# Reordering the vector engine's post-norm sums after the second block's attention output projection, with fewer filler matmuls before the residual is turned

A Trainium2 kernel in raw Bass, reviewed for correctness before it was run.

## The reference

~~~python
import math
import jax, jax.numpy as jnp
from jax import lax
import numpy as np
D_MODEL = 1024
BATCH = 1
SEQ = 256
DEPTH = 1
GRID_W = 64
HEAD_DIM = 64
NA_HEADS = 8
NA_KH_MAX = 8
NA_KW = 16
NA_WIDTH = NA_HEADS * HEAD_DIM
SWA_Q_HEADS = 8
SWA_KV_HEADS = 2
SWA_WINDOW = 128
SWA_BLOCK = 128
SWA_Q_WIDTH = SWA_Q_HEADS * HEAD_DIM
SWA_KV_WIDTH = SWA_KV_HEADS * HEAD_DIM
ROPE_THETA = 500000.0
ROPE_DIM = HEAD_DIM // 4
D_FF = 4 * D_MODEL
IN_WIDTH = 3 * NA_WIDTH + SWA_Q_WIDTH + 2 * SWA_KV_WIDTH + 2 * D_MODEL
IN_SPLITS = [
    NA_WIDTH,
    2 * NA_WIDTH,
    3 * NA_WIDTH,
    3 * NA_WIDTH + SWA_Q_WIDTH,
    3 * NA_WIDTH + SWA_Q_WIDTH + SWA_KV_WIDTH,
    3 * NA_WIDTH + SWA_Q_WIDTH + 2 * SWA_KV_WIDTH,
    3 * NA_WIDTH + SWA_Q_WIDTH + 2 * SWA_KV_WIDTH + D_MODEL,
]
DEEPNORM_ALPHA = (2.0 * DEPTH) ** 0.25
DEEPNORM_BETA = (8.0 * DEPTH) ** -0.25
LN_EPS = 1e-5
MASK_VALUE = -1e30
def layer_norm(x, g, b):
    xf = x.astype(jnp.float32)
    mu = jnp.mean(xf, axis=-1, keepdims=True)
    xc = xf - mu
    var = jnp.mean(xc * xc, axis=-1, keepdims=True)
    y = xc * lax.rsqrt(var + LN_EPS) * g.astype(jnp.float32) + b.astype(jnp.float32)
    return y.astype(x.dtype)
def partial_rotary(x, pos):
    half = ROPE_DIM // 2
    inv_freq = jnp.power(ROPE_THETA, -jnp.arange(0, ROPE_DIM, 2, dtype=jnp.float32) / ROPE_DIM)
    ang = pos.astype(jnp.float32)[:, None] * inv_freq[None, :]
    cos = jnp.cos(ang)[:, None, :]
    sin = jnp.sin(ang)[:, None, :]
    xr = x[..., :ROPE_DIM].astype(jnp.float32)
    x1, x2 = xr[..., :half], xr[..., half:]
    rot = jnp.concatenate([x1 * cos - x2 * sin, x2 * cos + x1 * sin], axis=-1)
    return jnp.concatenate([rot.astype(x.dtype), x[..., ROPE_DIM:]], axis=-1)
def neighbourhood_attention(q, k, v, rpb):
    B, S, H, Dh = q.shape
    rows = S // GRID_W
    kh = min(NA_KH_MAX, rows)
    kw = NA_KW
    qg = q.reshape(B, rows, GRID_W, H, Dh)
    kg = k.reshape(B, rows, GRID_W, H, Dh)
    vg = v.reshape(B, rows, GRID_W, H, Dh)
    cols = jnp.arange(GRID_W)
    col_start = jnp.clip(cols - kw // 2, 0, GRID_W - kw)
    col_idx = col_start[:, None] + jnp.arange(kw)[None, :]
    dc = col_idx - cols[:, None]
    scale = Dh ** -0.5
    def one_row(r):
        rs = jnp.clip(r - kh // 2, 0, rows - kh)
        kr = lax.dynamic_slice_in_dim(kg, rs, kh, axis=1)
        vr = lax.dynamic_slice_in_dim(vg, rs, kh, axis=1)
        kn = kr[:, :, col_idx]
        vn = vr[:, :, col_idx]
        qr = lax.dynamic_index_in_dim(qg, r, axis=1, keepdims=False)
        s = jnp.einsum('bwhd,bkwjhd->bhwkj', qr, kn).astype(jnp.float32) * scale
        dr = rs + jnp.arange(kh) - r
        bias = rpb[:, (dr + NA_KH_MAX - 1)[None, :, None], (dc + kw - 1)[:, None, :]]
        s = s + bias.astype(jnp.float32)[None]
        p = jax.nn.softmax(s.reshape(B, H, GRID_W, kh * kw), axis=-1)
        p = p.reshape(B, H, GRID_W, kh, kw).astype(v.dtype)
        return jnp.einsum('bhwkj,bkwjhd->bwhd', p, vn)
    out = lax.map(one_row, jnp.arange(rows))
    return jnp.moveaxis(out, 0, 1).reshape(B, S, H * Dh)
def windowed_gqa_with_sink(q, k, v, sink):
    B, S, Hq, Dh = q.shape
    G = k.shape[2]
    rep = Hq // G
    blk = SWA_BLOCK
    nb = S // blk
    qb = q.reshape(B, nb, blk, G, rep, Dh)
    pad = ((0, 0), (blk, blk), (0, 0), (0, 0))
    kp = jnp.pad(k, pad).reshape(B, nb + 2, blk, G, Dh)
    vp = jnp.pad(v, pad).reshape(B, nb + 2, blk, G, Dh)
    kb = jnp.concatenate([kp[:, :-2], kp[:, 1:-1], kp[:, 2:]], axis=2)
    vb = jnp.concatenate([vp[:, :-2], vp[:, 1:-1], vp[:, 2:]], axis=2)
    s = jnp.einsum('bnqgrd,bnkgd->bngrqk', qb, kb).astype(jnp.float32) * (Dh ** -0.5)
    qpos = jnp.arange(nb)[:, None] * blk + jnp.arange(blk)[None, :]
    kpos = jnp.arange(nb)[:, None] * blk - blk + jnp.arange(3 * blk)[None, :]
    rel = kpos[:, None, :] - qpos[:, :, None]
    valid = (jnp.abs(rel) <= SWA_WINDOW) & (kpos[:, None, :] >= 0) & (kpos[:, None, :] < S)
    s = jnp.where(valid[None, :, None, None], s, MASK_VALUE)
    sink_l = sink.astype(jnp.float32).reshape(1, 1, G, rep, 1, 1)
    m = jnp.maximum(jnp.max(s, axis=-1, keepdims=True), sink_l)
    e = jnp.exp(s - m)
    p = e / (jnp.sum(e, axis=-1, keepdims=True) + jnp.exp(sink_l - m))
    o = jnp.einsum('bngrqk,bnkgd->bnqgrd', p.astype(v.dtype), vb)
    return o.reshape(B, S, Hq * Dh)
def first_inputs(seed: int = 0) -> dict:
    key = jax.random.key(seed)
    ks = jax.random.split(key, 24)
    f32 = jnp.float32
    beta = DEEPNORM_BETA
    def nrm(k, shape, scale):
        return jax.random.normal(k, shape, f32) * scale
    col_scale = jnp.concatenate([
        jnp.ones((2 * NA_WIDTH,), f32), jnp.full((NA_WIDTH,), beta, f32),
        jnp.ones((SWA_Q_WIDTH + SWA_KV_WIDTH,), f32), jnp.full((SWA_KV_WIDTH,), beta, f32),
        jnp.ones((2 * D_MODEL,), f32)])
    w_in = nrm(ks[1], (DEPTH, D_MODEL, IN_WIDTH), D_MODEL ** -0.5) * col_scale
    return {
        "x": jax.random.normal(ks[0], (BATCH, SEQ, D_MODEL), f32),
        "ln0_g": 1.0 + nrm(ks[2], (D_MODEL,), 0.05),
        "ln0_b": nrm(ks[3], (D_MODEL,), 0.02),
        "w_in": w_in,
        "b_in": nrm(ks[4], (DEPTH, IN_WIDTH), 0.02),
        "na_rpb": nrm(ks[5], (DEPTH, NA_HEADS, 2 * NA_KH_MAX - 1, 2 * NA_KW - 1), 0.1),
        "swa_sink": nrm(ks[6], (DEPTH, SWA_Q_HEADS), 0.5),
        "w_branch_na": nrm(ks[7], (DEPTH, NA_WIDTH, D_MODEL), NA_WIDTH ** -0.5 * beta),
        "w_branch_swa": nrm(ks[8], (DEPTH, SWA_Q_WIDTH, D_MODEL), SWA_Q_WIDTH ** -0.5 * beta),
        "w_out": nrm(ks[9], (DEPTH, D_MODEL, D_MODEL), D_MODEL ** -0.5 * beta),
        "b_out": nrm(ks[10], (DEPTH, D_MODEL), 0.02),
        "ln1_g": 1.0 + nrm(ks[11], (DEPTH, D_MODEL), 0.05),
        "ln1_b": nrm(ks[12], (DEPTH, D_MODEL), 0.02),
        "w_ff1": nrm(ks[13], (DEPTH, D_MODEL, D_FF), D_MODEL ** -0.5 * beta),
        "b_ff1": nrm(ks[14], (DEPTH, D_FF), 0.02),
        "w_ff2": nrm(ks[15], (DEPTH, D_FF, D_MODEL), D_FF ** -0.5 * beta),
        "b_ff2": nrm(ks[16], (DEPTH, D_MODEL), 0.02),
        "ln2_g": 1.0 + nrm(ks[17], (DEPTH, D_MODEL), 0.05),
        "ln2_b": nrm(ks[18], (DEPTH, D_MODEL), 0.02),
    }
def first_block(x, ln0_g, ln0_b, w_in, b_in, na_rpb, swa_sink, w_branch_na, w_branch_swa,
              w_out, b_out, ln1_g, ln1_b, w_ff1, b_ff1, w_ff2, b_ff2, ln2_g, ln2_b):
    B, S, _ = x.shape
    pos = jnp.arange(S)
    h = layer_norm(x, ln0_g, ln0_b)
    for l in range(DEPTH):
        proj = h @ w_in[l] + b_in[l]
        qa, ka, va, qb, kb, vb, ga, gb = jnp.split(proj, IN_SPLITS, axis=-1)
        qa = qa.reshape(B, S, NA_HEADS, HEAD_DIM)
        ka = ka.reshape(B, S, NA_HEADS, HEAD_DIM)
        va = va.reshape(B, S, NA_HEADS, HEAD_DIM)
        qb = partial_rotary(qb.reshape(B, S, SWA_Q_HEADS, HEAD_DIM), pos)
        kb = partial_rotary(kb.reshape(B, S, SWA_KV_HEADS, HEAD_DIM), pos)
        vb = vb.reshape(B, S, SWA_KV_HEADS, HEAD_DIM)
        y_na = neighbourhood_attention(qa, ka, va, na_rpb[l]) @ w_branch_na[l]
        y_swa = windowed_gqa_with_sink(qb, kb, vb, swa_sink[l]) @ w_branch_swa[l]
        mixed = jax.nn.sigmoid(ga) * y_na + jax.nn.sigmoid(gb) * y_swa
        attn_out = mixed @ w_out[l] + b_out[l]
        h = layer_norm(DEEPNORM_ALPHA * h + attn_out, ln1_g[l], ln1_b[l])
        u = jnp.square(jax.nn.relu(h @ w_ff1[l] + b_ff1[l]))
        ffn_out = u @ w_ff2[l] + b_ff2[l]
        h = layer_norm(DEEPNORM_ALPHA * h + ffn_out, ln2_g[l], ln2_b[l])
    return h
DEPTH_2 = 2
N_A = DEPTH_2 // 2
N_B = DEPTH_2 - N_A
POOL_WINDOWS = (2, 4, 8, 16)
N_POOL_GROUPS = len(POOL_WINDOWS)
GROUP_CH = D_MODEL // N_POOL_GROUPS
N_Q_HEADS = D_MODEL // HEAD_DIM
N_KV_HEADS = 4
Q_PER_KV = N_Q_HEADS // N_KV_HEADS
WINDOW = 128
BLOCK = 128
ROPE_THETA_2 = 10000.0
ATTN_SCALE = 1.0 / math.sqrt(HEAD_DIM)
NEG_INF = -1e30
D_FF_2 = 2816
CONV_WIDTH = 3
RMS_EPS = 1e-6
def rms_norm(x, g):
    xf = x.astype(jnp.float32)
    y = xf * lax.rsqrt(jnp.mean(xf * xf, axis=-1, keepdims=True) + RMS_EPS)
    return (y * g.astype(jnp.float32)).astype(x.dtype)
def pool_mixer(h, w_pool, scale):
    B, S, D = h.shape
    hf = h.astype(jnp.float32)
    csum = jnp.concatenate([jnp.zeros((B, 1, D), jnp.float32), jnp.cumsum(hf, axis=1)], axis=1)
    t = jnp.arange(1, S + 1)
    diffs = []
    for gi, w in enumerate(POOL_WINDOWS):
        sl = slice(gi * GROUP_CH, (gi + 1) * GROUP_CH)
        lo = jnp.maximum(t - w, 0)
        cnt = jnp.minimum(t, w).astype(jnp.float32)
        mean = (csum[:, 1:, sl] - csum[:, lo, sl]) / cnt[None, :, None]
        diffs.append(mean - hf[..., sl])
    d = jnp.stack(diffs, axis=2).astype(h.dtype)
    y = jnp.einsum('bsgc,gcd->bsgd', d, w_pool).reshape(B, S, D)
    return y * scale
def conv_glu_ffn(h, w_in, conv_w, conv_b, w_out):
    S = h.shape[1]
    u = h @ w_in
    up = jnp.pad(u, ((0, 0), (CONV_WIDTH - 1, 0), (0, 0)))
    u = sum(conv_w[k] * up[:, k:k + S] for k in range(CONV_WIDTH)) + conv_b
    gate, val = jnp.split(u, 2, axis=-1)
    return (jax.nn.gelu(gate, approximate=True) * val) @ w_out
def rope(x, cos, sin):
    xf = x.astype(jnp.float32)
    x1, x2 = jnp.split(xf, 2, axis=-1)
    return jnp.concatenate([x1 * cos - x2 * sin, x2 * cos + x1 * sin], axis=-1).astype(x.dtype)
def rope_tables(positions):
    inv_freq = 1.0 / (ROPE_THETA_2 ** (jnp.arange(0, HEAD_DIM, 2, dtype=jnp.float32) / HEAD_DIM))
    ang = positions.astype(jnp.float32)[..., None] * inv_freq
    return jnp.cos(ang)[:, :, None, :], jnp.sin(ang)[:, :, None, :]
def band_blocks(t):
    B, S = t.shape[:2]
    nb = S // BLOCK
    tb = t.reshape(B, nb, BLOCK, N_KV_HEADS, HEAD_DIM)
    prev = jnp.pad(tb, ((0, 0), (1, 0), (0, 0), (0, 0), (0, 0)))[:, :-1]
    return jnp.concatenate([prev, tb], axis=2).astype(jnp.float32)
def swa_sink_attention(q, kk, vv, sinks):
    B, S = q.shape[:2]
    nb = S // BLOCK
    qb = q.reshape(B, nb, BLOCK, N_KV_HEADS, Q_PER_KV, HEAD_DIM).astype(jnp.float32) * ATTN_SCALE
    s = jnp.einsum('bnqhgd,bnkhd->bnhgqk', qb, kk)
    qi = jnp.arange(BLOCK)[:, None]
    kj = jnp.arange(2 * BLOCK)[None, :]
    rel = BLOCK + qi - kj
    blk = jnp.arange(nb)[:, None, None]
    valid = (rel >= 0) & (rel < WINDOW) & (blk * BLOCK + kj - BLOCK >= 0)
    s = jnp.where(valid[None, :, None, None], s, NEG_INF)
    sink = sinks.astype(jnp.float32).reshape(N_KV_HEADS, Q_PER_KV)[None, None, :, :, None, None]
    m = jnp.maximum(jnp.max(s, axis=-1, keepdims=True), sink)
    p = jnp.exp(s - m)
    denom = jnp.sum(p, axis=-1) + jnp.exp(sink - m)[..., 0]
    o = jnp.einsum('bnhgqk,bnkhd->bnhgqd', p, vv) / denom[..., None]
    o = o.transpose(0, 1, 4, 2, 3, 5).reshape(B, S, N_Q_HEADS * HEAD_DIM)
    return o.astype(q.dtype)
def second_inputs(seed: int = 0) -> dict:
    key = jax.random.key(seed)
    ks = jax.random.split(key, 20)
    f32 = jnp.float32
    D, F = D_MODEL, D_FF_2
    HQD, HKVD = N_Q_HEADS * HEAD_DIM, N_KV_HEADS * HEAD_DIM
    def gain(k, shape):
        return 1.0 + 0.05 * jax.random.normal(k, shape, f32)
    x = jax.random.normal(ks[0], (BATCH, SEQ, D), f32)
    positions = jnp.broadcast_to(jnp.arange(SEQ, dtype=jnp.int32)[None, :], (BATCH, SEQ))
    return {
        "x": x,
        "positions": positions,
        "mix_pre_g": gain(ks[1], (DEPTH_2, D)),
        "mix_post_g": gain(ks[2], (DEPTH_2, D)),
        "pool_w": jax.random.normal(ks[3], (N_A, N_POOL_GROUPS, GROUP_CH, GROUP_CH), f32) * GROUP_CH ** -0.5,
        "pool_scale": 1.0 + 0.1 * jax.random.normal(ks[4], (N_A, D), f32),
        "kv_norm_g": gain(ks[5], (D,)),
        "w_kv": jax.random.normal(ks[6], (D, 2 * HKVD), f32) * D ** -0.5,
        "w_q": jax.random.normal(ks[7], (N_B, D, HQD), f32) * D ** -0.5,
        "w_o": jax.random.normal(ks[8], (N_B, HQD, D), f32) * HQD ** -0.5,
        "sinks": jax.random.normal(ks[9], (N_B, N_Q_HEADS), f32),
        "ffn_pre_g": gain(ks[10], (DEPTH_2, D)),
        "ffn_post_g": gain(ks[11], (DEPTH_2, D)),
        "ffn_w_in": jax.random.normal(ks[12], (DEPTH_2, D, 2 * F), f32) * D ** -0.5,
        "ffn_conv_w": jax.random.normal(ks[13], (DEPTH_2, CONV_WIDTH, 2 * F), f32) * CONV_WIDTH ** -0.5,
        "ffn_conv_b": 0.01 * jax.random.normal(ks[14], (DEPTH_2, 2 * F), f32),
        "ffn_w_out": jax.random.normal(ks[15], (DEPTH_2, F, D), f32) * F ** -0.5,
    }
def second_block(x, positions, mix_pre_g, mix_post_g, pool_w, pool_scale, kv_norm_g, w_kv,
              w_q, w_o, sinks, ffn_pre_g, ffn_post_g, ffn_w_in, ffn_conv_w, ffn_conv_b, ffn_w_out):
    B, S, D = x.shape
    cos, sin = rope_tables(positions)
    kk = vv = None
    for layer in range(DEPTH_2):
        h = rms_norm(x, mix_pre_g[layer])
        if layer < N_A:
            m = pool_mixer(h, pool_w[layer], pool_scale[layer])
        else:
            if layer == N_A:
                hkv = rms_norm(x, kv_norm_g)
                kv = (hkv @ w_kv).reshape(B, S, 2, N_KV_HEADS, HEAD_DIM)
                k_shared = rope(kv[:, :, 0], cos, sin)
                kk, vv = band_blocks(k_shared), band_blocks(kv[:, :, 1])
            j = layer - N_A
            q = rope((h @ w_q[j]).reshape(B, S, N_Q_HEADS, HEAD_DIM), cos, sin)
            m = swa_sink_attention(q, kk, vv, sinks[j]) @ w_o[j]
        x = x + rms_norm(m, mix_post_g[layer])
        f = conv_glu_ffn(rms_norm(x, ffn_pre_g[layer]), ffn_w_in[layer], ffn_conv_w[layer],
                         ffn_conv_b[layer], ffn_w_out[layer])
        x = x + rms_norm(f, ffn_post_g[layer])
    return x
def setup_inputs(seed=0):
    out = dict(first_inputs(seed))
    for name, value in second_inputs(seed + 1).items():
        if name != "x":
            out[name + "_2"] = value
    return out
def reference(
    x, ln0_g, ln0_b, w_in, b_in, na_rpb, swa_sink, w_branch_na, w_branch_swa, w_out, b_out,
    ln1_g, ln1_b, w_ff1, b_ff1, w_ff2, b_ff2, ln2_g, ln2_b, positions_2, mix_pre_g_2,
    mix_post_g_2, pool_w_2, pool_scale_2, kv_norm_g_2, w_kv_2, w_q_2, w_o_2, sinks_2,
    ffn_pre_g_2, ffn_post_g_2, ffn_w_in_2, ffn_conv_w_2, ffn_conv_b_2, ffn_w_out_2,
):
    x = first_block(
        x, ln0_g, ln0_b, w_in, b_in, na_rpb, swa_sink, w_branch_na, w_branch_swa, w_out, b_out,
        ln1_g, ln1_b, w_ff1, b_ff1, w_ff2, b_ff2, ln2_g, ln2_b,
    )
    return second_block(
        x, positions_2, mix_pre_g_2, mix_post_g_2, pool_w_2, pool_scale_2, kv_norm_g_2, w_kv_2,
        w_q_2, w_o_2, sinks_2, ffn_pre_g_2, ffn_post_g_2, ffn_w_in_2, ffn_conv_w_2,
        ffn_conv_b_2, ffn_w_out_2,
    )
_drawn_inputs = setup_inputs
def setup_inputs(seed=0):
    import zlib
    import numpy as np
    out = dict(_drawn_inputs(seed))
    spreads = {}
    factors = {'b_in': 6.442,
     'na_rpb': 8.0,
     'swa_sink': 8.0,
     'w_branch_swa': 2.695,
     'b_ff1': 3.956,
     'sinks_2': 3.289,
     'ffn_conv_b_2': 3.724}
    for name, (base, spread) in spreads.items():
        noise = np.random.default_rng([zlib.crc32(name.encode()), seed]).standard_normal(out[name].shape)
        drawn = base * np.exp(spread * noise) if base else spread * noise
        out[name] = __import__('jax').numpy.asarray(drawn.astype(out[name].dtype))
    for name, factor in factors.items():
        out[name] = (out[name] * factor).astype(out[name].dtype)
    return out
~~~

## The kernel before

This version passed the check below.

Parts that the change does not touch are left out, as marked.

~~~python
from contextlib import ExitStack
import numpy as np
import concourse.bass as bass
from concourse import mybir
F32 = mybir.dt.float32
F32R = mybir.dt.float32r
BF16 = mybir.dt.bfloat16
I32 = mybir.dt.int32
ALU = mybir.AluOpType
ACT = mybir.ActivationFunctionType
AX_X = mybir.AxisListType.X
P = 128
T = 256
TT = T // P
D = 1024
DC = D // P
HD = 64
HEADS_NA = 8
HEADS_SWA = 8
HEADS_2 = 16
GRID_W = 64
GRID_ROWS = T // GRID_W
KW = 16
F1 = 4096
F2 = 2816
ALPHA = float(2.0 ** 0.25)
LN_EPS = 1e-5
RMS_EPS = 1e-6
MASKED = -1e30
SCALE = float(HD) ** -0.5
POOL_WINDOWS = (2, 4, 8, 16)
BAND0 = P + POOL_WINDOWS[-1]
BAND_W = BAND0 + P
UNIT = 2048
UC = UNIT // DC
WIDE = UNIT // 2
RING = 3
U_QKV = 0
U_GATE = U_QKV + 9
U_BRANCH = U_GATE + 8
U_WOUT = U_BRANCH + 4
U_FF = U_WOUT + 4
PAIRS1 = F1 // (2 * P)
U_POOL = U_FF + 2 * PAIRS1
U_GLU0 = U_POOL + 1
PAIRS2 = F2 // (2 * P)
U_KV = U_GLU0 + 3 * PAIRS2
U_Q = U_KV + 2
U_WO = U_Q + 4
U_GLU1 = U_WO + 4
N_UNITS = U_GLU1 + 3 * PAIRS2
SWAPS = {U_BRANCH + 1: U_BRANCH + 2, U_BRANCH + 2: U_BRANCH + 1, U_FF + 2 * PAIRS1 - 4: U_FF + 2 * PAIRS1 - 3, U_FF + 2 * PAIRS1 - 3: U_FF + 2 * PAIRS1 - 4}
# ... lines 53 to 56 left out
STREAM_BREAKS = ((U_BRANCH + 1, U_FF), (U_FF + 2 * PAIRS1 - 4, U_POOL), (U_GLU0 + 3 * PAIRS2 - 5, U_Q), (U_WO, U_GLU1), (U_GLU1 + 3 * PAIRS2 - 5, N_UNITS))
# ... lines 58 to 69 left out
JOINT_PAIRS = PAIRS2 - 2
JOINT_UNITS = 2 * (JOINT_PAIRS - 1)
# ... lines 72 to 80 left out
UP_INDEX = {n: q for q, n in enumerate(output_tile_units())}
def ff_joint(j):
    return 2 <= j < PAIRS1 - 2
FF_JOINT = PAIRS1 - 4
FF_JOINT_UNITS = [U_FF + 2 * j - 1 for j in range(PAIRS1) if ff_joint(j)]
FF_LAST_UNITS = [U_FF + 2 * PAIRS1 - 5, U_FF + 2 * PAIRS1 - 4]
# ... lines 87 to 92 left out
GATES_PAUSE = (1, 8)
OUT_MOST = 2
LN1, LN2, MIXPRE0, MIXPOST0, FFNPRE0, FFNPOST0, MIXPRE1, MIXPOST1, FFNPRE1, FFNPOST1 = range(10)
S_LN0 = 10
POST = (MIXPOST0, FFNPOST0, MIXPOST1, FFNPOST1)
PRE = (FFNPRE0, MIXPRE1, FFNPRE1)
BOTH = TT
ROOTS = [(LN1, 0), (LN1, 1), (LN2, 0), (MIXPRE0, 0), (LN2, 1), (MIXPRE0, 1), (MIXPOST0, 0), (MIXPOST0, 1),
# ... lines 101 to 103 left out
ROOT = {root: i for i, root in enumerate(ROOTS)}
HALF = D // 2
VECTOR_PAIRS = (("ln0_g", "ln0_b"), ("ln1_g", "ln1_b"), ("ln2_g", "ln2_b"), ("pool_scale", "mix_post0"),
                ("ffn_post0", "mix_post1"), ("ffn_post1",))
N_VECTORS = sum(len(pair) for pair in VECTOR_PAIRS)
TURN_LN1 = 0
X_LN0, X_O1, X_MIXED, X_LN1, X_POOL, X_FFN0, X_KV, X_Q, X_O2, X_FFN1 = range(10)
SWA_ORDER = [0, 4, 1, 5, 2, 6, 3, 7]
ORDER_2 = [0, 4, 1, 5, 2, 6, 3, 7, 8, 12, 9, 13, 10, 14, 11, 15]
PARAM_WIDTHS = [
# ... lines 114 to 119 left out
CONST_WIDTHS = [
# ... lines 121 to 129 left out
PAR, N_PAR = offsets(PARAM_WIDTHS)
CON, N_CON = offsets(CONST_WIDTHS)
TWO_PI_PARTS = (6.25, 0.03125, 0.001934051513671875, 1.2556659146e-6)
ROUND_MAGIC = 12582912.0
PI_BELOW = 3.1415925
# ... lines 135 to 166 left out
STRAIGHT = Straight()
GLU_ROUNDS = (PAIRS2 - 5) // 2
def build(nc, x, w_stream, params, consts, bands, rpb, positions, out):
    ctx = ExitStack()
    with ctx:
        def sb(name, shape, dt=F32):
            return ctx.enter_context(nc.sbuf_tensor(name, shape, dt))
        def sem(name):
            return ctx.enter_context(nc.semaphore(name))
# ... lines 176 to 205 left out
        vec_store = nc.dram_tensor("vec_store", (N_VECTORS * D,), F32, kind="Internal").ap()
# ... lines 207 to 212 left out
        BIAS_ROWS = GRID_ROWS + 2
        BIAS_W = BIAS_ROWS * GRID_W
        REGION = max(HEADS_NA * BIAS_W, 3104)
# ... lines 216 to 240 left out
        ups = ctx.enter_context(nc.psum_tensor("ups", [P, RING + 1, 2 * T], F32))
        up = [ups[:, b, :] for b in (0, 2, 3)]
        aux = ups[:, 1, :]
        downs = ctx.enter_context(nc.psum_tensor("downs", [P, 4, 2 * T], F32))
# ... lines 245 to 387 left out
        DOWN_BASE = {U_FF: 0, U_GLU0: 3, U_GLU1: 6}
        TURN = {MIXPOST0: 1, FFNPOST0: 2, MIXPOST1: 3}
        @block.sync
        def _(sp):
# ... lines 392 to 433 left out
            for t, q in ((0, 0), (0, 1), (1, 0)):
                sp.wait_ge(x_new, 4 * POST.index(FFNPOST1) + 2 * t + q + 1)
                sp.dma_start(out[t * P:(t + 1) * P, q * HALF:(q + 1) * HALF], tok(res, t, q)).then_inc(out_stored, 16)
            sp.wait_ge(x_part, 3)
# ... lines 438 to 529 left out
        def _(act):
# ... lines 531 to 712 left out
            for t in range(TT):
                for q in range(2):
# ... lines 715 to 718 left out
                    mean_square(MIXPOST0, t, q, down[2 * t + q][:, :], sq_ready)
            def fill(k_post, k_pre, name, which):
                def squares(t, q):
                    act.wait_ge(x_new, new_at(k_post, t, q))
                    mean_square(k_pre, t, q, tok(res, t, q), pre_squared)
                squares(0, 0)
                for c in range(DC):
                    if c % 2 == 0:
                        act.wait_ge(x_turned, 4 * TURN[k_post] + c // 2 + 1)
                    a.activation(x_hi[which % 2][:, c, :], turned_chunk(c), ACT.Copy, scale=pcol(name, c))\
                        .then_inc(x_hi_ready, 1)
# ... lines 730 to 742 left out
            def glu_pair(at, base, layer, j):
# ... lines 744 to 749 left out
                for kind in range(2):
# ... lines 751 to 753 left out
                    if (j or kind) and not (ends and kind):
                        next_split(at, units[kind])
                    if kind and j == 0:
                        gelu()
                    act.wait_ge(up_read, at.up(UP_INDEX[units[kind]] + 1))
# ... lines 759 to 764 left out
                    ins.then_inc(conv_first, 1)
                    if kind == 0 and ends:
                        gelu()
                if ends:
# ... lines 769 to 777 left out
            def glu(base, layer):
# ... lines 779 to 786 left out
                for j in range(3 + 2 * GLU_ROUNDS, PAIRS2):
                    glu_pair(STRAIGHT, base, layer, j)
            fill(MIXPOST0, FFNPRE0, "ffn_pre0", X_FFN0)
            next_split(STRAIGHT, U_POOL)
            load_rows(row_a, 5, row_a_landed)
# ... lines 792 to 803 left out
            for t in range(TT):
                for q in range(2):
                    act.wait_ge(x_new, 4 * POST.index(FFNPOST0) + 2 * t + q + 1)
                    mean_square(MIXPRE1, t, q, tok(res, t, q), pre_squared)
            for c in range(DC):
# ... lines 809 to 813 left out
            ACT_SPLITS = {0: U_Q + 2, 2: U_Q + 3, 4: U_WO, 5: U_WO + 1, 6: U_WO + 2}
# ... lines 815 to 861 left out
            for t in range(TT):
                for q in range(2):
                    act.wait_ge(*((wo_done, q + 1) if t == 0 else (unit_done, U_WO + q + 3)))
                    mean_square(MIXPOST1, t, q, wo_bank[t][q][:, :], sq_ready)
            fill(MIXPOST1, FFNPRE1, "ffn_pre1", X_FFN1)
            next_split(STRAIGHT, U_WO + 3)
            glu(U_GLU1, 1)
            post_squares(U_GLU1, U_GLU1 + 3 * PAIRS2 - 1, FFNPOST1)
            act.wait_ge(x_new, 4 * POST.index(FFNPOST1) + 4)
            act.dma_start(out[P:T, HALF + HALF // 2:D], res[:, 1, HALF + HALF // 2:D]).then_inc(out_stored, 16)
        @block.tensor
        def _(pe):
# ... lines 874 to 886 left out
            def tile(at, n, t, fill, chunks_from=None):
# ... lines 888 to 892 left out
                for c in range(DC):
                    if chunks_from is not None and t == 0:
                        pe.wait_ge(x_ready, chunks_from + c + 1)
                    ins = product(up[s][:, t * T:(t + 1) * T], c * UC + t * P, s, x_hi[fill % 2][:, c, :],
# ... lines 897 to 899 left out
            def first_unit(n, fill, low="with", ahead_of_low=None, second_halves=None):
# ... lines 901 to 904 left out
                def term(w, x, c, first, last):
                    for t in range(2):
                        ins = m(up[s][:, t * T:(t + 1) * T], w[:, c * UC + t * P:c * UC + (t + 1) * P], x[:, c, :],
                                start=(first and c == 0 and t == 0), stop=(last and c == DC - 1), skip_group_check=True)
                    return ins
                for c in range(DC):
# ... lines 911 to 913 left out
                    if low == "with":
                        term(lo_of(n), x_hi[fill % 2], c, False, False)
                    if second_halves is not None and c == 1:
                        second_halves()
                if low == "second":
# ... lines 919 to 963 left out
            def glu_unit(at, n, fill, kind, joint=True):
                glu_tile(at, n, 0, fill, kind, joint)
                glu_tile(at, n, 1, fill, kind, joint)
            def first_glu_units(base, fill, k_pre, k_post):
                pe.wait_ge(w_hi_ready, base + 2)
                for n in (base, base + 1):
                    if reads_before(n):
                        pe.wait_ge(up_read, reads_before(n))
                def term(kind, w, x, c, first, last):
                    for t in range(2):
                        ins = m(glu_bank(kind, t)[:, 0:T], w[:, c * UC + t * P:c * UC + (t + 1) * P], x[:, c, :],
                                start=(first and c == 0), stop=(last and c == DC - 1), skip_group_check=True)
                    return ins
                for c in range(DC):
# ... lines 978 to 980 left out
                    if c == 1:
                        turn_second_halves(k_post)
                pe.wait_ge(w_lo_ready, base + 1)
                for c in range(DC):
# ... lines 985 to 999 left out
            def last_sums(n, pairs):
                for t in range(TT):
                    for k, (slot, ready) in enumerate(pairs):
# ... lines 1003 to 1005 left out
                        for qs in (((0, 1),) if t == 0 else ((0,), (1,))):
# ... lines 1007 to 1013 left out
                            for q, c, w in whole:
                                ins = m(down[2 * t + q][:, :], mid_hi[slot][:, c, ts], w_lo[sl][:, w], start=False,
                                        stop=(k == 1 and c == 1), skip_group_check=True)
                                if k == 1 and c == 1 and 2 * t + q < 3:
                                    ins.then_inc(down_done, 1)
                        if t == 1:
                            ins.then_inc(unit_done, 1)
            def last_sums_by_bank(n, pairs):
                for t in range(TT):
                    for q in range(2):
                        for k, (slot, ready) in enumerate(pairs):
# ... lines 1025 to 1027 left out
                            for c in range(2):
                                ins = token_product(down[2 * t + q][:, :], mid_hi[slot][:, c, ts], mid_lo[slot][:, c, ts],
                                                    slice(c * D + q * HALF, c * D + (q + 1) * HALF), sl, False,
                                                    k == 1 and c == 1)
                            if (t, q) == (1, 1):
                                ins.then_inc(unit_done, 1)
                        if (t, q) != (1, 1):
                            ins.then_inc(down_done, 1)
            def sum_unit(at, n, j, slots, first):
                s = n % RING
                pe.wait_ge(w_lo_ready, at.unit(n + 1))
                for t in range(TT):
                    for q in range(2):
                        for c in range(2):
                            ins = token_product(down[2 * t + q][:, :], mid_hi[j % slots][:, c, t * P:(t + 1) * P],
                                                mid_lo[j % slots][:, c, t * P:(t + 1) * P],
                                                slice(c * D + q * HALF, c * D + (q + 1) * HALF), s,
                                                first and c == 0, False)
                ins.then_inc(unit_done, 1)
            def spread(k):
                pe.wait_ge(rstd_ready, ROOT[k, BOTH] + 1)
                if PRE.index(k):
                    pe.wait_ge(rows_ready, PRE.index(k))
                for t in range(TT):
                    ins = m(row_bank(k)[:, t * P:(t + 1) * P], stat[:, k, 2 + t:3 + t].to_broadcast([P, P]), ident[:, :],
                            start=True, stop=True, skip_group_check=True)
                ins.then_inc(rows_done, 1)
            def keep_busy(bank, count):
                for _ in range(count):
                    m(bank[:, 0:P + T], ident_bf[:, :], mask2_bf[:, :], start=True, stop=True, skip_group_check=True)
            def keep_busy_early(count):
                for _ in range(count):
                    m(aux[:, 0:P], ident[:, :], ident[:, :], start=True, stop=True, skip_group_check=True)
            def turn_half(source, t, q, last, whole=None):
                for c in range(4 * q, 4 * q + 4):
                    if whole is not None and c == 4 * q + 2:
                        pe.wait_ge(*whole)
                    ins = nc.tensor.transpose(down[c // 2][:, (c % 2) * T + t * P:(c % 2) * T + (t + 1) * P],
                                              source[:, t, c * P:(c + 1) * P], ident[:, :])
                    if last and c % 2:
                        ins.then_inc(x_turned, 1)
            def turn_first_halves(k_post, fill_bank):
                pe.wait_ge(x_new, new_at(k_post, 0, 0))
                turn_half(res, 0, 0, False)
                keep_busy(fill_bank, 4)
                pe.wait_ge(x_part, POST.index(k_post) // 2 + 1)
                turn_half(res, 1, 0, True, (x_new, new_at(k_post, 1, 0)))
            def turn_second_halves(k_post):
                for t in range(TT):
                    pe.wait_ge(x_new, new_at(k_post, t, 1))
                    turn_half(res, t, 1, t == 1)
            pe.wait_ge(const_ready, 1)
            keep_busy_early(17)
            for t in range(TT):
                for c in range(DC):
                    if t and c in (0, 2):
                        pe.wait_ge(xn_part, c // 2 + 1)
                    elif c == 4 * t:
                        pe.wait_ge(xn_ready, t + 1)
                    ins = nc.tensor.transpose(down[c // 2][:, (c % 2) * T + t * P:(c % 2) * T + (t + 1) * P],
                                              xn_tok[:, t, c * P:(c + 1) * P], ident[:, :])
                    if t and c % 2:
                        ins.then_inc(ln0_turned, 1)
            keep_busy_early(3)
            def gate_tile(k):
                tile(STRAIGHT, U_GATE + k // 2, k % 2, X_LN0)
            def turn_values(first, bank):
                pe.wait_ge(up_read, first // 2 + 1)
                pe.wait_ge(x_ready, DC)
                for tl in range(2):
                    for kc in range(TT):
                        ins = nc.tensor.transpose(bank[:, tl * T + kc * P:tl * T + (kc + 1) * P],
# ... lines 1100 to 1109 left out
            def chunk_term(n, w, x, c, start, stop):
                for t in range(2):
                    ins = m(up[n % RING][:, t * T:(t + 1) * T], w[:, c * UC + t * P:c * UC + (t + 1) * P],
                            x[X_LN0 % 2][:, c, :], start=(start and t == 0), stop=stop, skip_group_check=True)
                return ins
            def low_weights(n, c, stop):
# ... lines 1116 to 1120 left out
            BEHIND = 3
# ... lines 1122 to 1142 left out
            pe.wait_ge(vec_ready, 1)
            nc.tensor.transpose(aux[:, 0:P], vec_cols[:, :], ident[:, :]).then_inc(vec_turned, 1)
            for n in range(U_QKV + 2, U_GATE):
                tile(STRAIGHT, n, 0, X_LN0)
# ... lines 1147 to 1172 left out
            def attend_pair(h, chunk, fill, v, plan):
                pe.wait_ge(pt_ready, h + 2)
                banks = (down[3],) if fill == X_O2 else (down[3], aux)
                if chunk >= len(banks):
                    pe.wait_ge(x_ready, DC * fill + chunk - len(banks) + 1)
                bank = banks[chunk % len(banks)]
                for k, (kc, src, width, q0) in enumerate(plan):
                    for half in range(2):
# ... lines 1181 to 1206 left out
            def branch_tile(q, o):
# ... lines 1208 to 1213 left out
                for c in range(4):
                    ins = product(bank[:, (o % 2) * T:(o % 2 + 1) * T], c * 512 + o * P, n % RING,
                                  x_hi[X_O1 % 2][:, 4 * swa + c, :], x_lo[X_O1 % 2][:, 4 * swa + c, :],
                                  c == 0 and o % 2 == 0, c == 3)
                if o == 3:
                    ins.then_inc(unit_done, 1)
            PAIRS_A = 8
# ... lines 1221 to 1223 left out
            pe.wait_ge(vec_copied, 1)
            m(aux[:, 0:T], ccol("perm1", 0, P), proj[:, 16, :], start=True, stop=True, skip_group_check=True)\
                .then_inc(rot_done, 1)
            for kc in range(TT):
                ins = nc.tensor.transpose(aux[:, T + kc * P:T + (kc + 1) * P], proj[:, 17, kc * P:(kc + 1) * P], ident[:, :])
            ins.then_inc(v_turned, 1)
            gate_tile(1)
# ... lines 1231 to 1269 left out
            for t in range(TT):
                if t:
                    keep_busy(up[1], 11)
                else:
                    for q in range(2):
# ... lines 1275 to 1302 left out
            last_sums_by_bank(U_FF + 2 * PAIRS1 - 2, [(j % 3, j + 1) for j in (PAIRS1 - 2, PAIRS1 - 1)])
            keep_busy(aux, 17)
            pe.wait_ge(band_landed, 16)
            pe.wait_ge(up_read, UP_INDEX[U_GLU0])
            for t in range(TT):
                if t:
                    keep_busy(down[0], 13)
                pe.wait_ge(band_scaled, t + 1)
                for c in range(DC):
# ... lines 1312 to 1322 left out
            def pool_part(gr, t, lower):
                out_ap = down[2 * t + gr // 2][:, (gr % 2) * UC:(gr % 2 + 1) * UC]
                for c in range(2):
                    x, w = 2 * gr + c, slice(gr * 512 + c * UC, gr * 512 + (c + 1) * UC)
                    high, low = x_hi[X_POOL % 2][:, x, t * P:(t + 1) * P], x_lo[X_POOL % 2][:, x, t * P:(t + 1) * P]
                    if lower:
                        pe.wait_ge(x_ready, DC * X_POOL + x + 1)
                        ins = m(out_ap, low, w_hi[n % RING][:, w], start=False, stop=(c == 1), skip_group_check=True)
                    else:
                        pe.wait_ge(x_hi_ready, hi_ready(X_POOL, x))
                        m(out_ap, high, w_hi[n % RING][:, w], start=(c == 0 and gr % 2 == 0), stop=False,
                          skip_group_check=True)
                        ins = m(out_ap, high, w_lo[n % RING][:, w], start=False, stop=False, skip_group_check=True)
                return ins
            pool_part(0, 0, False)
            pool_part(0, 1, False)
            pool_part(1, 0, False)
            pool_part(0, 0, True)
            pool_part(1, 0, True).then_inc(pool_done, 1)
            pool_part(1, 1, False)
            pool_part(2, 0, False)
            pool_part(3, 0, False)
            pool_part(2, 0, True)
            pool_part(3, 0, True).then_inc(pool_done, 1)
            pool_part(0, 1, True)
            pool_part(1, 1, True).then_inc(pool_done, 1)
            pool_part(2, 1, False)
            pool_part(3, 1, False)
            pool_part(2, 1, True)
            ins = pool_part(3, 1, True)
            ins.then_inc(unit_done, 1)
            keep_busy(aux, 6)
            turn_first_halves(MIXPOST0, aux)
            def glu(base, fill, k_pre, k_post):
                layer = (U_GLU0, U_GLU1).index(base)
                first_glu_units(base, fill, k_pre, k_post)
                def units(at, j):
                    glu_unit(at, base + 3 * j - 1, fill, 0)
                    glu_unit(at, base + 3 * j, fill, 1)
                    pe.wait_ge(mid_ready, PAIRS1 + PAIRS2 * layer + at.pair(j))
                    sum_unit(at, base + 3 * j + 1, j - 1, 2, j == 1)
                for j in range(1, 3):
                    units(STRAIGHT, j)
                with pe.Fori(0, GLU_ROUNDS) as i:
                    at = Looped(i, 4, 2)
                    units(at, 3)
                    units(at, 4)
                for j in (PAIRS2 - 2, PAIRS2 - 1):
                    for kind, n in enumerate(glu_ups(base, j)):
                        glu_unit(STRAIGHT, n, fill, kind, False)
                made = PAIRS1 + PAIRS2 * (layer + 1)
                pe.wait_ge(mid_ready, made - 2)
                sum_unit(STRAIGHT, base + 3 * PAIRS2 - 3, PAIRS2 - 3, 2, False)
                last_sums(base + 3 * PAIRS2 - 2, [((PAIRS2 - 2) % 2, made - 1), (2, made)])
            glu(U_GLU0, X_FFN0, FFNPRE0, MIXPOST0)
            def turn_token(t, q):
                pe.wait_ge(x_new, 4 * POST.index(FFNPOST0) + 2 * t + q + 1)
                for c in range(4 * q, 4 * q + 4):
                    ins = nc.tensor.transpose(turned_token(c, t), res[:, t, c * P:(c + 1) * P], ident[:, :])
                    if t and c % 2:
                        ins.then_inc(x_turned, 1)
                if t == 0:
                    ins.then_inc(kv_turned, 1)
            def value_term(t, c, x, w):
                return m(up[U_KV % RING][:, t * UC:(t + 1) * UC], x[X_KV % 2][:, c, t * P:(t + 1) * P],
                         w[:, c * UC:(c + 1) * UC], start=(t == 0 and c == 0 and x is x_hi and w is v_hi),
                         stop=(c == DC - 1 and x is x_lo), skip_group_check=True)
            v_hi, v_lo = hi_of(U_KV), lo_of(U_KV)
            turn_token(0, 0)
# ... lines 1392 to 1425 left out
            def score2(h):
                if h % 4 == 0:
                    pe.wait_ge(rot_ready, 3 + 2 + h // 4)
                if h == 0:
                    pe.wait_ge(x_new, 4 * POST.index(FFNPOST0) + 4)
                    pe.wait_ge(mask_ready, 1)
                else:
# ... lines 1433 to 1446 left out
            def out_chunk(q, c, t):
# ... lines 1448 to 1450 left out
                pe.wait_ge(x_ready, DC * X_O2 + c + 1)
                ins = wide_product(wo_bank[t][q][:, :], x_hi[X_O2 % 2][:, c, t * P:(t + 1) * P],
                                   x_lo[X_O2 % 2][:, c, t * P:(t + 1) * P], hi_of(n), lo_of(n), c)
                if t == 1 and c % 4 == 3:
                    ins.then_inc(unit_done, 1)
                elif c == DC - 1:
                    ins.then_inc(wo_done, 1)
            OUT_FIRST = {2: (0, 0), 3: (1, 1), 4: (1, 2), 5: (1, 3), 6: (1, 4), 7: (1, 5)}
            OUT_SECOND = {2: (0, 1), 3: (0, 2), 4: (0, 3), 5: (0, 4), 6: (0, 5), 7: (0, 6)}
# ... lines 1460 to 1462 left out
            def query_half(t, half):
                n = U_Q + 3
                s = n % RING
                if t == 0 and half == 0:
                    pe.wait_ge(w_lo_ready, n + 1)
                    pe.wait_ge(up_read, reads_before(n))
                for c in range(4 * half, 4 * half + 4):
                    ins = product(up[s][:, t * T:(t + 1) * T], c * UC + t * P, s, x_hi[X_Q % 2][:, c, :],
                                  x_lo[X_Q % 2][:, c, :], c == 0, c == DC - 1)
                if t == 1 and half == 1:
                    ins.then_inc(unit_done, 1)
            score2(0)
# ... lines 1475 to 1480 left out
                if p == 0:
                    tile(STRAIGHT, U_Q + 2, 1, X_Q)
                    pe.wait_ge(up_read, UP_INDEX[U_KV] + 1)
                if p == 1:
                    partners(U_Q + 2, 8)
                if p == 2:
                    partners(U_Q + 3, 10)
                if p == 3:
                    out_pair(1, 0)
                turn(16 + 2 * p, causal_turn)
                if p == 0:
                    pe.wait_ge(rot_read, 5)
                if p < 2:
                    query_half(p, 0)
                else:
                    out_pair(*OUT_FIRST[p])
                turn(16 + 2 * p + 1, causal_turn)
                if p < 2:
                    query_half(p, 1)
                else:
                    out_pair(*OUT_SECOND[p])
                attend2(2 * p)
            out_pair(1, DC - 2)
            for t in range(TT):
                for q in range(2):
                    out_chunk(q, DC - 1, t)
            keep_busy(down[2], 9)
            turn_first_halves(MIXPOST1, wo_bank[0][0])
            glu(U_GLU1, X_FFN1, FFNPRE1, MIXPOST1)
        @block.vector
        def _(dve):
            v = nc.vector
            chain = Chain(dve, dve_chain)
            def split(at, n):
                s = n % RING
                dve.wait_ge(w_hi_ready, at.unit(n + 1))
                v.tensor_tensor(lo_of(n), w32[s][:, :], hi_of(n).bitcast(F32), ALU.subtract).then_inc(w_lo_ready, 1)
            def next_split(at, n):
                if n + RING < N_UNITS:
                    split(at, n + RING)
            stats6 = scores[0][:, 0:24].rearrange("p (t s) -> p t s", t=TT)
            mv = scores[0][:, 32:36].rearrange("p (t s) -> p t s", t=TT)
            for t in range(TT):
                dve.wait_ge(x_landed[t], 16)
                for q in range(2):
                    ins = v.bn_stats(stats6[:, t, 6 * q:6 * q + 6], x_tok[:, t, q * 512:(q + 1) * 512])
                chain.link(ins)
                chain.link(v.bn_aggr(mv[:, t, :], stats6[:, t, :]))
                v.tensor_scalar(stat[:, S_LN0, t:t + 1], mv[:, t, 1:2], LN_EPS, None, ALU.add).then_inc(ln0_var, 1)
            for t in range(TT):
                dve.wait_ge(ln0_rstd, t + 1)
                edges = (0, HALF // 2, HALF, D) if t else (0, D)
                for first, last in zip(edges, edges[1:]):
                    ins = v.tensor_scalar(xn_tok[:, t, first:last], x_tok[:, t, first:last], mv[:, t, 0:1],
                                          stat[:, S_LN0, 2 + t:3 + t], ALU.subtract, ALU.mult)
# ... lines 1536 to 1588 left out
            for n in range(U_QKV, U_GATE - 1):
# ... lines 1590 to 1594 left out
                if n == U_QKV + 1:
                    dve.wait_ge(vec_turned, 1)
                    v.tensor_copy(vec_rows[:, :], aux[:, 0:P]).then_inc(vec_copied, 1)
                if n == U_QKV + 2:
                    dve.wait_ge(const_ready, 1)
# ... lines 1600 to 1638 left out
            def attention_out(fill, chunk):
                dve.wait_ge(x_hi_ready, hi_count[fill] + chunk + 1)
                bank = down[3] if fill == X_O2 else (down[3], aux)[chunk % 2]
                v.tensor_tensor(x_lo[fill % 2][:, chunk, :], bank[:, 0:T], x_hi[fill % 2][:, chunk, :].bitcast(F32),
                                ALU.subtract).then_inc(x_ready, 1)
# ... lines 1644 to 1654 left out
            denominators(0, False)
            values_out(3, aux, v_dst(v_tok_swa, 0, 1), 1, col=T)
            rotate(3, aux, 16, 1, ccol("cos1", 0, T), ccol("sin1", 0, T))
            denominators(1, False)
            next_split(STRAIGHT, U_GATE - 1)
# ... lines 1660 to 1702 left out
            def rows_out(k):
                dve.wait_ge(rows_done, PRE.index(k) + 1)
                v.tensor_copy(rows[k % 2][:, 0:T], row_bank(k)[:, 0:T]).then_inc(rows_ready, 1)
                dve.wait_ge(rows_ready, PRE.index(k) + 1)
            def variance(k, t, count):
                sums = sums_of(k)
                if t == BOTH:
# ... lines 1710 to 1811 left out
            for t in range(TT):
                for q in range(2):
# ... lines 1814 to 1817 left out
                    ins = sum_moments(t, q, down[2 * t + q])
                    if t and q == 0:
                        variance(MIXPRE0, 0, (pre_squared, 2))
                layer_variance(LN2, t, ins)
                for q in range(2):
# ... lines 1823 to 1826 left out
                    dve.wait_ge(centred, 2 * t + q + 1)
                    v.scalar_tensor_tensor(out=tok(res, t, q), in0=tok(s_tok, t, q), scalar=stat[:, LN2, 2 + t:3 + t],
                                           in1=row_half(row_b, 1, q), op0=ALU.mult, op1=ALU.add).then_inc(h2_ready, 1)
            for k in range(2):
                ins = v.memset(glu_u[k][:, :, 0:2], 0.0)
            chain.link(ins)
            variance(MIXPRE0, 1, (pre_squared, 4))
            scale_later_band()
            for c in range(DC):
                dve.wait_ge(x_hi_ready, hi_ready(X_POOL, c | 1))
                v.scalar_tensor_tensor(out=x_lo[X_POOL % 2][:, c, :], in0=diff[c // 2][:, (c % 2) * T:(c % 2 + 1) * T],
                                       scalar=pcol("mix_pre0", c), in1=x_hi[X_POOL % 2][:, c, :].bitcast(F32),
                                       op0=ALU.mult, op1=ALU.subtract).then_inc(x_ready, 1)
            dve.wait_ge(row_a_landed, 48)
            down_bank = [[down[0], down[1]], [down[2], down[3]]]
            def add_half(k, t, q, pieces=1):
                dve.wait_ge(post_gained, 4 * POST.index(k) + 2 * t + q + 1)
                dve.wait_ge(rstd_ready, ROOT[k, t] + 1)
                width = HALF // pieces
                for i in range(pieces):
                    cols = slice(q * HALF + i * width, q * HALF + (i + 1) * width)
                    ins = v.scalar_tensor_tensor(out=res[:, t, cols], in0=s_tok[:, t, cols],
                                                 scalar=stat[:, k, 2 + t:3 + t], in1=res[:, t, cols], op0=ALU.mult,
                                                 op1=ALU.add)
                    if i < pieces - 1:
                        ins.then_inc(x_part, 1)
                ins.then_inc(x_new, 1)
            def gain_half(k, banks, row, t, q):
                dve.wait_ge(sq_ready, 4 * POST.index(k) + 2 * t + q + 1)
                if q == 1:
                    variance(k, t, (sq_ready, 4 * POST.index(k) + 2 * t + 2))
                v.tensor_tensor(tok(s_tok, t, q), banks[t][q][:, :], row_half(*row, q), ALU.mult).then_inc(post_gained, 1)
            def mix_sums(k, banks, buf, which, landed):
                row = (buf, which)
                dve.wait_ge(*landed)
                if POST.index(k):
                    dve.wait_ge(x_new, 4 * POST.index(k))
                gain_half(k, banks, row, 0, 0)
                gain_half(k, banks, row, 0, 1)
                gain_half(k, banks, row, 1, 0)
                add_half(k, 0, 0)
                gain_half(k, banks, row, 1, 1)
                add_half(k, 1, 0, 2)
                add_half(k, 0, 1)
                add_half(k, 1, 1)
            def ffn_sums(k, banks, buf, which, landed):
                dve.wait_ge(*landed)
                dve.wait_ge(x_new, 4 * POST.index(k))
                for t in range(TT):
                    for q in range(2):
                        gain_half(k, banks, (buf, which), t, q)
                    for q in range(2):
                        add_half(k, t, q, 2 if (k, t, q) == (FFNPOST1, 1, 1) else 1)
            dve.wait_ge(h2_ready, 4)
            mix_sums(MIXPOST0, down_bank, row_a, 1, (row_a_landed, 48))
            next_split(STRAIGHT, U_POOL - 2)
            lower([("ffn_pre0", X_FFN0)])
            def glu_pair(at, base, layer, j, k_pre):
                first = PAIRS2 * layer
                units = glu_ups(base, j)
                ends = j == PAIRS2 - 1
                for kind in range(2):
                    n = units[kind]
                    upper, u = glu_halves(kind)[0], glu_u[kind][:, :, 2:T + 2]
                    if joint(j):
                        dve.wait_ge(low_copied, FF_JOINT + 2 * at.pair(j) + kind - 1 + layer * JOINT_UNITS)
                        chain.link(v.tensor_tensor(u, upper, pair_view(probs[kind][:, :]), ALU.add))
                        upper = u
                    else:
                        dve.wait_ge(unit_done, at.unit(n + 1))
                    v.tensor_tensor(u, upper, twice(rows[k_pre % 2][:, 0:T]), ALU.mult).then_inc(up_read, 1)
                    if n == base:
                        next_split(at, n - 1)
                    if not (ends and kind):
                        next_split(at, units[kind])
                    dve.wait_ge(conv_first, 2 * at.pair(first + j) + kind + 1)
# ... lines 1903 to 1927 left out
            def glu(base, layer, k_pre):
                variance(k_pre, BOTH, (pre_squared, 4 * PRE.index(k_pre) + 8))
                dve.wait_ge(rstd_ready, ROOT[k_pre, BOTH] + 1)
                next_split(STRAIGHT, base - 2)
# ... lines 1932 to 1951 left out
            next_split(STRAIGHT, U_GLU0 + 3 * PAIRS2 - 2)
            variance(MIXPRE1, BOTH, (pre_squared, 4 * PRE.index(MIXPRE1) + 8))
            for c in range(DC):
                dve.wait_ge(x_hi_ready, hi_count[X_Q] + (c | 3) + 1)
# ... lines 1956 to 1987 left out
            BETWEEN_MAXIMA = 5
            DVE_SPLITS = {0: U_Q + 1, 1: U_Q + 2, 3: U_Q + 3, 5: U_WO}
# ... lines 1990 to 1994 left out
            for p in range(8):
                if p and p != BETWEEN_MAXIMA:
                    attention_out(X_O2, p - 1)
                if p + 1 < 8:
# ... lines 1999 to 2013 left out
            attention_out(X_O2, 7)
            mix_sums(MIXPOST1, wo_bank, row_b, 1, (row_b_landed, 32))
            lower([("ffn_pre1", X_FFN1)])
            glu(U_GLU1, 1, FFNPRE1)
# ... lines 2018 to 2111 left out
def kernel(**inputs):
# ... lines 2113 to 2125 left out
    args = [nc.dram_tensor(k, a.shape, mybir.dt.from_np(a.dtype), kind="ExternalInput").ap() for k, a in arrays.items()]
    out = nc.dram_tensor("result", (T, D), F32, kind="ExternalOutput").ap()
# ... lines 2128 to 2131 left out
~~~

## The change

The step after the second attention's output projection is a latency chain: gain, add to the residual, transpose, feed the next GLU. The change brings token tile 1's variance forward and adds the first halves of both token tiles to the residual before the last gain multiply, so the tensor engine can start turning tile 1 sooner. The variance call is split out of `gain_half` so it is not issued twice, and `MIXPOST0` keeps its old order. The filler matmuls between the two first-half turns become a parameter, 4 for the first mixer and 1 for the second, because the wait they cover is now shorter.

~~~diff
--- before.py
+++ after.py
@@ -1065,12 +1065,12 @@
                     ins = nc.tensor.transpose(down[c // 2][:, (c % 2) * T + t * P:(c % 2) * T + (t + 1) * P],
                                               source[:, t, c * P:(c + 1) * P], ident[:, :])
                     if last and c % 2:
                         ins.then_inc(x_turned, 1)
-            def turn_first_halves(k_post, fill_bank):
+            def turn_first_halves(k_post, fill_bank, fillers):
                 pe.wait_ge(x_new, new_at(k_post, 0, 0))
                 turn_half(res, 0, 0, False)
-                keep_busy(fill_bank, 4)
+                keep_busy(fill_bank, fillers)
                 pe.wait_ge(x_part, POST.index(k_post) // 2 + 1)
                 turn_half(res, 1, 0, True, (x_new, new_at(k_post, 1, 0)))
             def turn_second_halves(k_post):
                 for t in range(TT):
@@ -1351,9 +1351,9 @@
             pool_part(2, 1, True)
             ins = pool_part(3, 1, True)
             ins.then_inc(unit_done, 1)
             keep_busy(aux, 6)
-            turn_first_halves(MIXPOST0, aux)
+            turn_first_halves(MIXPOST0, aux, 4)
             def glu(base, fill, k_pre, k_post):
                 layer = (U_GLU0, U_GLU1).index(base)
                 first_glu_units(base, fill, k_pre, k_post)
                 def units(at, j):
@@ -1504,9 +1504,9 @@
             for t in range(TT):
                 for q in range(2):
                     out_chunk(q, DC - 1, t)
             keep_busy(down[2], 9)
-            turn_first_halves(MIXPOST1, wo_bank[0][0])
+            turn_first_halves(MIXPOST1, wo_bank[0][0], 1)
             glu(U_GLU1, X_FFN1, FFNPRE1, MIXPOST1)
         @block.vector
         def _(dve):
             v = nc.vector
@@ -1850,12 +1850,14 @@
                                                  op1=ALU.add)
                     if i < pieces - 1:
                         ins.then_inc(x_part, 1)
                 ins.then_inc(x_new, 1)
-            def gain_half(k, banks, row, t, q):
+            def post_variance(k, t):
+                variance(k, t, (sq_ready, 4 * POST.index(k) + 2 * t + 2))
+            def gain_half(k, banks, row, t, q, with_variance=True):
                 dve.wait_ge(sq_ready, 4 * POST.index(k) + 2 * t + q + 1)
-                if q == 1:
-                    variance(k, t, (sq_ready, 4 * POST.index(k) + 2 * t + 2))
+                if q == 1 and with_variance:
+                    post_variance(k, t)
                 v.tensor_tensor(tok(s_tok, t, q), banks[t][q][:, :], row_half(*row, q), ALU.mult).then_inc(post_gained, 1)
             def mix_sums(k, banks, buf, which, landed):
                 row = (buf, which)
                 dve.wait_ge(*landed)
@@ -1863,11 +1865,17 @@
                     dve.wait_ge(x_new, 4 * POST.index(k))
                 gain_half(k, banks, row, 0, 0)
                 gain_half(k, banks, row, 0, 1)
                 gain_half(k, banks, row, 1, 0)
-                add_half(k, 0, 0)
-                gain_half(k, banks, row, 1, 1)
-                add_half(k, 1, 0, 2)
+                if k == MIXPOST1:
+                    post_variance(k, 1)
+                    add_half(k, 0, 0)
+                    add_half(k, 1, 0, 2)
+                    gain_half(k, banks, row, 1, 1, False)
+                else:
+                    add_half(k, 0, 0)
+                    gain_half(k, banks, row, 1, 1)
+                    add_half(k, 1, 0, 2)
                 add_half(k, 0, 1)
                 add_half(k, 1, 1)
             def ffn_sums(k, banks, buf, which, landed):
                 dve.wait_ge(*landed)
~~~

## The check

The check is the build for the chip, then a run in the instruction-level simulator with its race detector on. The run must end, and the outputs must be finite and agree with the reference within bounds. The ways it can end:

A. it passes
B. a data race: two accesses to the same memory (SBUF, PSUM or DRAM) that nothing orders, a PSUM bank conflict among them
C. a semaphore race: a wait that different increments can meet, or an increment or clear that is not ordered with a wait and can change what the wait sees
D. deadlock or hang: instructions wait on each other for ever, whether the build finds the cycle, the simulator stops, or the run times out
E. NaN or inf turns up in an output or on the way
F. wrong values: finite, but they differ from the reference by more than the check allows
G. a read of memory that was never written or still holds another tile's data, or an access out of bounds
H. the build refuses the kernel: no space, an operand or instruction that the hardware rules do not allow, or a check of the builder such as low-precision accumulation
I. the chip stops the program with an error

## The review, before the run

**Semaphore counts on the vector engine.** For `MIXPOST1`, `POST.index` is 2, so the base count is 8.
- The gains still run (0,0), (0,1), (1,0), (1,1), so `post_gained` goes 9, 10, 11, 12.
- `add_half` waits for 9 at (0,0), 11 at (1,0), 10 at (0,1) and 12 at (1,1). Each is reached by an earlier instruction on the same queue, so there is no deadlock.
- The adds keep the order (0,0), (1,0), (0,1), (1,1). `new_at` and both `x_part` counts therefore keep their meaning.
- `post_variance(k, 1)` waits for `sq_ready` 12. The scalar engine supplies that from the projection alone, with no dependence on the adds.
- The variance order, tile 0 then tile 1, still matches `ROOTS`. `with_variance=False` prevents a second call.

**Fillers.** `keep_busy(fill_bank, 1)` writes `wo_bank[0][0]` after `x_new` at (0,0), and gain (0,0) has read that bank by then. Filler results are never used, so the count does not affect values.

**Residual and `s_tok`.** The transposes of tile 1's first half wait for `x_part` and then for `new_at(k_post, 1, 0)`. Gain (1,1) writes only `tok(s_tok, 1, 1)`, which `add_half` (1,1) reads after its `post_gained` wait. This is safe, and the arithmetic is unchanged.

**PSUM: the last read of `wo_bank[1][1]`.** All eight banks belong to `ups` (four) and `downs` (four). The location of `wo_bank[1][1]` follows from the visible code:
- It is not `down[2]`, because `keep_busy(down[2], 9)` runs straight after the projection with no wait.
- It is not `down[3]`, which is the X_O2 attention output bank while the projection accumulates.
- It is not `down[0]` or `down[1]`. `turn_half(res, 0, 0, False)` could already overwrite those before gain (1,1) in the version that passed.
- It is therefore one of the four `ups` banks.

The GLU's first units write all four `ups` banks. `term` writes `glu_bank(kind, t)[:, 0:T]` with a start for each of two kinds and two `t`, the same columns each time, so these are four distinct banks. They cannot be `downs`, which hold the turned residual at that point and the sums later.

**What lets the tensor engine reach that write?** The chain to chunk 0 is:
1. The first piece of `add_half(k, 1, 0, 2)` increments `x_part`.
2. `turn_half(res, 1, 0, True, ...)` turns chunks 0 and 1 and increments `x_turned`.
3. The scalar engine in `fill` makes `x_hi` chunk 0 and increments `x_hi_ready`.
4. `first_glu_units` issues its chunk 0 terms.

Before the change, gain (1,1) preceded `add_half` (1,0) on the vector queue, so this chain also covered the bank read. Now `gain_half(k, banks, row, 1, 1, False)` comes after both pieces of that add, and nothing in the chain covers it.

Other waits do not close the gap:
- `up_read` with `reads_before(n)` counts reads of projection tiles, and `gain_half(k, banks, row, 1, 1, False)` increments only `post_gained`.
- `w_hi_ready` concerns weights.
- `turn_second_halves(k_post)` does wait for an `x_new` that follows gain (1,1), but it is called under `if c == 1:`, after the chunk 0 and 1 terms.

The two can also meet in time. After the first `x_part`, the vector engine has a 256-column add and then a 512-column PSUM read. The other path needs two transposes, one 256-column activation and a matmul. The lengths are similar, and the Trainium skill's PSUM page treats a matmul write against a vector read of one bank and quadrant as a collision.

`MIXPOST0` is not exposed: its banks are `downs`, and it keeps the old order.

**Least trusted place:** gain (1,1) placed after `add_half(k, 1, 0, 2)`, against the chunk 0 terms of `first_glu_units`. The left-out lines of that loop would need a wait on a later vector event to save it, and the earlier version had no need for one.

A 9%, B 84%, C 1%, D 1%, E 1%, F 3%, G 0.5%, H 0.3%, I 0.2%

Forecast: B

## The result

The version failed with a data race.

~~~text
PsumBankConflict: PSUM bank conflict (core 0): PE WRITE(ups) and the earlier DVE READ(ups) both use PSUM bank 0, partitions 0-31, and nothing orders them: the earlier instruction is DVE instruction #678 and engine PE is only synchronized with DVE instructions through #677. Two engines may not access one 2048-byte PSUM bank within the same 32-partition quadrant at the same time, reads included and whether or not their bytes overlap (here partitions 0-127 on DVE and 0-127 on PE): the bank is one single-ported RAM per partition and the hardware does not arbitrate. On trn2 the NEFF runs to completion and NRT reports TRAINIUM_NC_ERROR_TYPE_PSUM_COLLISION (NRT_EXEC_COMPLETED_WITH_ERR, code 1004), a colliding read can return corrupted data and a colliding Activation or DVE write is mostly dropped; measured for every pairing of a PE write, an Activation read or write and a DVE read or write in one block, clean across quadrants and across banks. Order the two with a semaphore wait, or put them on different banks. (neuron-cc's scheduler fences such pairs, in a pass concourse does not run; Tile serializes the accesses to each PSUM bank.)
Prior Instruction I-8263 : DVE TensorTensor wait:S[sq_ready]>=12 out=[dt.float32@proj_set+1536:[[4608, 128], [1, 512]]] in=[dt.float32@ups_set:[[2048, 128], [1, 512]], dt.float32@gates_set+2560:[[4096, 128], [1, 512]]] op=AluOpType.mult  update:S[post_gained]++1
Current Instruction I-6045 :  PE Matmult out=[dt.float32@ups_set:[[2048, 128], [1, 256]]] in=[dt.float32r@x_both1_set:[[4096, 128], [1, 256]], dt.float32r@w_hi0_set:[[2048, 128], [1, 128]]] start_tensor_calc=True stop_tensor_calc=False tile_size=(128, 128) tile_position=(0, 0) 
~~~

## The repair

A later version passed the same check. Against the failing version:

~~~diff
--- before.py
+++ after.py
@@ -1500,18 +1500,19 @@
                 else:
                     out_pair(*OUT_SECOND[p])
                 attend2(2 * p)
             out_pair(1, DC - 2)
             for t in range(TT):
                 for q in range(2):
                     out_chunk(q, DC - 1, t)
             keep_busy(down[2], 9)
             turn_first_halves(MIXPOST1, wo_bank[0][0], 1)
+            pe.wait_ge(post_gained, 4 * POST.index(MIXPOST1) + 4)
             glu(U_GLU1, X_FFN1, FFNPRE1, MIXPOST1)
         @block.vector
         def _(dve):
             v = nc.vector
             chain = Chain(dve, dve_chain)
             def split(at, n):
                 s = n % RING
                 dve.wait_ge(w_hi_ready, at.unit(n + 1))
                 v.tensor_tensor(lo_of(n), w32[s][:, :], hi_of(n).bitcast(F32), ALU.subtract).then_inc(w_lo_ready, 1)
~~~

## Why

The fault is the new order in `mix_sums` for `MIXPOST1`. `add_half(k, 1, 0, 2)` now comes before `gain_half(k, banks, row, 1, 1, False)`; before the change it came after.

The vector instruction in the message is that gain. `MIXPOST1` is the third entry of `POST`, so its index is 2. The wait for `sq_ready` at (1,1) is 4·2 + 2·1 + 1 + 1 = 12, which matches `wait:S[sq_ready]>=12`. The output offset 1536 is 1024 + 512, token tile 1, second half. The input is `ups` at offset 0, 512 columns wide, so the projection's last bank is `ups` bank 0.

The tensor instruction is a chunk 0 term of `first_glu_units`. The operand `x_both1` fits `X_FFN1 % 2`, which is 9 % 2 = 1. It has offset 0 and `start_tensor_calc=True`, so `c` is 0. The weight is ring slot 0 at offset 0, so `t` is 0. Adding up the unit constants gives `U_GLU1` = 101. Slot 0 therefore belongs to unit 102, the GLU's second unit, with 102 % 3 = 0. The term writes columns 0 to 255 of the same `ups` bank 0.

The order of events is as follows.
1. The vector engine finishes tile 1's first half. The first piece increments `x_part` and the second increments `x_new`.
2. The tensor engine waits for both inside `turn_first_halves`, turns the four chunks and enters the GLU.
3. The scalar engine makes chunk 0 of `x_hi`, and the tensor engine issues its chunk 0 terms.
4. Gain (1,1) sits on the vector queue directly after that second piece, and nothing on the tensor side waits for it before those terms.

The message says the tensor engine is synchronized through vector instruction #677, while the gain is #678. That fits the second piece of the add being #677, though the mapping is inferred from code order. `turn_second_halves(k_post)` waits for later `x_new` values that would cover the gain. In the printed code it is called at `if c == 1:`, after the chunk 0 terms.

In the earlier version the gain stood before `add_half(k, 1, 0, 2)`. The waits for that add's increments then ordered the bank read too, although they were written for the residual.

The repair is the single line `pe.wait_ge(post_gained, 4 * POST.index(MIXPOST1) + 4)` before `glu(U_GLU1, ...)`. Its value is 12. Each gain adds one to `post_gained`, four per post-norm, so the twelfth increment is gain (1,1) itself. The write now waits for the completion of the read it would disturb, and the three earlier gains are covered by queue order. This cures the fault and does not merely silence the check.

It adds no deadlock. In code order the tensor engine issues the projection before the wait, and the scalar engine issues the squares behind `sq_ready` 12 before `fill`. The gain's own wait therefore needs nothing that comes after the new one. The `rstd_ready` waits of the two adds before it are served by left-out code, and the passing run shows that they are met.

The filler count of 1, the `post_variance` split and the `MIXPOST0` branch have nothing to do with the race. All three remain in the version that passed.

The runs do not show whether the two instructions overlap in time. They also do not show whether the repaired order is faster than the original. No timing is printed.

## On a chip

Yes, if the two overlap in time, which no run above shows. The Trainium skill's PSUM page says that a tensor-engine write and a vector read of one bank and quadrant are not arbitrated: the run ends with status 1004 and the colliding read mostly returns wrong data. By the code, a matmul that came wholly before the gain would also have replaced 256 of the 512 projection columns the gain still had to read.

## The review in hindsight

The review named the cause, the place and the letter. Two steps decided it. It first worked out by exclusion that the last projection bank lies in `ups`, which the message confirms as bank 0. It then followed the chain from `x_part` to the chunk 0 terms and saw that gain (1,1) had moved behind it. It also checked that `turn_second_halves` comes too late, after the chunk 1 terms.

One flaw lies in its timing remark: "The other path needs two transposes, one 256-column activation and a matmul." That leaves out the wait for the second add piece and the two transposes behind it. The call `turn_half(res, 1, 0, True, (x_new, new_at(k_post, 1, 0)))` makes the tensor engine wait for that piece at chunk 2, before it can enter the GLU. Of those two vector instructions only the gain is unordered, as "only synchronized with DVE instructions through #677" bears out. The forecast does not depend on this point.

## What to carry to other kernels

When instructions on one engine are reordered, list every access that the later semaphore increments used to cover, including PSUM reads those semaphores were never named for. An increment does not order what stands behind it on its queue, so moving a read behind it can leave the next writer of that bank unguarded. Check the first write to each reused bank against the last read of it by each engine, and wait for the increment of the reading instruction itself or for one that is ordered after that read's completion.
